# A change to a kernel

A Trainium2 kernel in raw Bass. Each change is traced through the code before it is run; then its result is given, and at the end why.

## The inputs

From the reference program:

~~~python
D_MODEL = 2048
BATCH = 1
SEQ = 256
DEPTH = 2
CHUNK = 64
N_MIXERS = 2
N_A = (DEPTH + N_MIXERS - 1) // N_MIXERS
N_B = DEPTH // N_MIXERS
NORM_EPS = 1e-6
SGU_BLOCK = 128
SGU_WIDTH = 2 * D_MODEL
SGU_GROUPS = 16
SGU_GROUP_DIM = SGU_WIDTH // SGU_GROUPS
MLA_HEADS = 16
Q_LORA_RANK = 448
KV_LORA_RANK = 512
QK_NOPE_DIM = 128
QK_ROPE_DIM = 64
V_HEAD_DIM = 128
MLA_WIDTH = MLA_HEADS * V_HEAD_DIM
ROPE_THETA = 10000.0
Q_BLOCK = 128
DEPTH_2 = 1
HG_HEADS = 8
HG_KDIM = 128
HG_VDIM = 128
HG_QF = HG_HEADS * HG_KDIM
HG_WIDTH = HG_HEADS * HG_VDIM
HG_CHUNK = 64
AT_HEADS = 16
AT_KV_HEADS = 2
AT_HEAD_DIM = 64
AT_GROUP = AT_HEADS // AT_KV_HEADS
AT_WIDTH = AT_HEADS * AT_HEAD_DIM
AT_KV_WIDTH = AT_KV_HEADS * AT_HEAD_DIM
WINDOW = 128
BLOCK = 128
D_FF = 4 * D_MODEL
EPS = 1e-6
SPLIT_SIZES = (HG_QF, HG_QF, HG_WIDTH, HG_WIDTH, AT_WIDTH, AT_KV_WIDTH, AT_KV_WIDTH, D_MODEL, D_MODEL)
D_IN = sum(SPLIT_SIZES)
_drawn_inputs = setup_inputs
def setup_inputs(seed=0):
    out = dict(first_inputs(seed))
    for name, value in second_inputs(seed + 1).items():
        if name != "x":
            out[name + "_2"] = value
    return out
def setup_inputs(seed=0):
    import zlib
    import numpy as np
    out = dict(_drawn_inputs(seed))
    spreads = {}
    factors = {'ada_b': 2.765,
     'sgu_norm_g': 5.411,
     'sgu_b_s': 4.506,
     'mla_q_norm_g': 7.779,
     'mla_kv_norm_g': 3.465,
     'q_norm_2': 3.831,
     'k_norm_2': 5.216,
     'sinks_2': 27.317}
    for name, (base, spread) in spreads.items():
        noise = np.random.default_rng([zlib.crc32(name.encode()), seed]).standard_normal(out[name].shape)
        drawn = base * np.exp(spread * noise) if base else spread * noise
        out[name] = __import__('jax').numpy.asarray(drawn.astype(out[name].dtype))
    for name, factor in factors.items():
        out[name] = (out[name] * factor).astype(out[name].dtype)
    return out
~~~

## The kernel

This version passes the check below. Parts that the changes do not touch are left out, as marked.

~~~python
from contextlib import ExitStack, contextmanager
import concourse.bass as bass
import numpy as np
from concourse import mybir
ALU = mybir.AluOpType
ACT = mybir.ActivationFunctionType
F32 = mybir.dt.float32
F32R = mybir.dt.float32r
BF16 = mybir.dt.bfloat16
U32 = mybir.dt.uint32
AX = mybir.AxisListType.X
P = 128
T = 2
S = 256
D = 2048
KT = D // P
W2 = 4096
NB = 512
EPS = 1e-6
RAWS = 4
CHUNKS = 4
CW = 1024
AHEAD = 3
LAND = 64
MLA_SCALE = (128 + 64) ** -0.5
NEG = -1e30
C_ID, C_TRI, C_ROPE, C_MASK, C_DIST, C_SLOPE, C_END = 0, 128, 256, 512, 896, 1280, 1296
A_C, A_PRE, A_POST, A_MIX, A_FFN, A_KVG, A_ROWS = 0, 16, 48, 80, 96, 112, 116
B_ADA, B_BS, B_QG, B_ROWS = 0, 96, 112, 116
def constants():
    c = np.zeros((P, C_END), np.float32)
    i = np.arange(P)
    c[:, C_ID:C_ID + P] = np.eye(P)
    c[:, C_TRI:C_TRI + P] = (i[:, None] // 64 == i[None, :] // 64) & (i[:, None] <= i[None, :])
    freq = np.float32(10000.0) ** (-np.arange(0, 64, 2, dtype=np.float32) / np.float32(64))
    ang = freq[:, None] * np.arange(S, dtype=np.float32)[None, :]
# ... lines 37 to 49 left out
    def __init__(self, base=0):
        self.base, self.each, self.turn = base, 0, None
    def at(self, more=0):
        v = self.base + more
        return v if self.turn is None else self.turn * self.each + v
class Counts:
    def __init__(self):
        self.by = {k: Count() for k in ("raw", "chunk", "acc", "stg", "tg", "ada", "nrm", "dv", "ac", "po", "head", "swa", "hg", "sq", "kept")}
        self.raw, self.chunk, self.acc, self.stg, self.tg, self.ada, self.nrm, self.dv, self.ac, self.po, self.head, self.swa, self.hg, self.sq, self.kept = self.by.values()
@contextmanager
def turns(eng, n, n_turns, **each):
    start = {k: c.base for k, c in n.by.items()}
    with eng.Fori(0, n_turns) as i:
        for k, c in n.by.items():
            c.each, c.turn = each.get(k, 0), i
        yield i
    wrong = {k: c.base - start[k] for k, c in n.by.items() if c.base - start[k] != c.each and not (k == "raw" and c.base == start[k])}
    assert not wrong, wrong
    for k, c in n.by.items():
        c.turn, c.base = None, start[k] + n_turns * c.each
ADA_HEAD = 32
EARLY = 8
MIXED = 136
STAGED = 2 * 64
def raw_of(chunk):
    g = chunk // 2
    if g < EARLY:
        return 8 * (g // 2 + 1) + g
    return ADA_HEAD + g + (min(g, MIXED) - EARLY) // 2
def build(nc, d, out):
    ctx = ExitStack()
    with ctx:
        def sb(name, shape, dt=F32):
            return ctx.enter_context(nc.sbuf_tensor(name, shape, dt))
        def sem(name):
            return ctx.enter_context(nc.semaphore(name))
# ... lines 86 to 93 left out
        acc = sb("acc", [P, NB])
# ... lines 95 to 104 left out
        with nc.sbuf_tensor("ws", [P, 16, P], F32) as ws, nc.sbuf_tensor("wt", [P, 16, P], F32) as wt:
            pass
        with ExitStack() as over:
            def ov(name, shape):
                return over.enter_context(nc.sbuf_tensor(name, shape, F32))
# ... lines 110 to 118 left out
            h_junk = over.enter_context(nc.sbuf_tensor("h_junk", [P, T, P], BF16))
# ... lines 120 to 127 left out
        h_q, h_f, kdup = h_qf[:, 0, :, :], h_qf[:, 1, :, :], h_qf
        oml, lb = tf[:, :, :].rearrange("p a b -> p (a b)"), stage[:, :, :].rearrange("p a b -> p (a b)")
# ... lines 130 to 138 left out
        ident = cst[:, C_ID:C_ID + P]
        tri = cst[:, C_TRI:C_TRI + P]
        ps = ctx.enter_context(nc.psum_tensor("ps", [P, 8, NB], F32))
        landed = [sem(f"raw_landed{k}") for k in range(RAWS)]
        raw_free, hi_ready, lo_ready, chunk_used = (sem(k) for k in ("raw_free", "hi_ready", "lo_ready", "chunk_used"))
        acc_free, stage_free = sem("acc_free"), sem("stage_free")
        small_landed, x_landed, gain_landed, rows_landed = (sem(k) for k in ("small_landed", "x_landed", "gain_landed", "rows_landed"))
# ... lines 146 to 159 left out
        h_in, h_fg, h_log, h_turned, h_cumk, h_diff, h_exp, h_prod, h_amm, h_am, h_ktk, h_upd, h_st, h_om, h_sq, h_v1, h_sd1, h_done = (
            sem(f"h_{k}") for k in ("in", "fg", "log", "turned", "cumk", "diff", "exp", "prod", "amm", "am", "ktk", "upd", "st", "om", "sq", "v1", "sd1", "done"))
        q_ss, q_sd, q_normed, q_turned, q_kept, q_rows = (sem(k) for k in ("q_ss", "q_sd", "q_normed", "q_turned", "q_kept", "q_rows"))
        stored = sem("stored")
        lb_diff, lb_exp, h_gn, h_kf = (sem(k) for k in ("lb_diff", "lb_exp", "h_gn", "h_kf"))
        wt_zero, h_a_zero = sem("wt_zero"), sem("h_a_zero")
        lb_ready = sem("lb_ready")
        block = ctx.enter_context(nc.Block())
        def kslab(w, r, col, width=NB, kts=4):
            return w.rearrange("(k p) n -> p k n", p=P)[:, kts * r:kts * (r + 1), bass.ds(col, width)]
        def load(sp, n, *parts):
            k = n.raw.base % RAWS
            sp.wait_ge(raw_free, n.raw.at(1))
            for place, source, adds in parts:
                sp.dma_start(place(raw[:, k, :]), source).then_inc(landed[k], adds)
            n.raw.base += 1
        def whole(kts=4, width=NB):
            return lambda s: s[:, 0:kts * width].rearrange("p (k n) -> p k n", k=kts)
        def sp_block(sp, n, w, col, k0=0, slabs=4, ada=None, half=0):
            for g in range(slabs):
                load(sp, n, (whole(), kslab(w, k0 + g, col), LAND))
                if ada is not None and g % 2:
                    load(sp, n, (whole(), kslab(ada[0], 2 * half + g // 2, ada[1]), LAND))
        def sp_pairs(sp, n, w, col, n_turns, k0=0, slabs=4, ada=None):
            per = 8 * slabs // 4 + (4 if ada is not None else 0)
            with turns(sp, n, n_turns, raw=per) as i:
                for b in range(2):
                    a = None if ada is None else (ada[0], i * NB + ada[1])
                    sp_block(sp, n, w, i * (2 * NB) + (col + b * NB), k0, slabs, a, b)
        @block.sync
        def _(sp):
# ... lines 191 to 236 left out
                    q0 = i * (4 * 192) + j * 192
                    load(sp, n,
                         (lambda s: whole()(s)[0:112, :, 0:192], uq[:, :, bass.ds(q0, 192)], 16),
                         (lambda s: whole()(s)[0:112, :, 192:224], uq[:, :, bass.ds(q0 + 160, 32)], 16),
                         (lambda s: whole()(s)[0:112, :, 224:256], uq[:, :, bass.ds(q0 + 128, 32)], 16),
                         (lambda s: whole()(s)[:, :, 256:512], ukv[:, :, bass.ds(i * 1024 + j * 256, 256)], 16))
                    load(sp, n, (whole(), kslab(w, j, i * NB + 1024), LAND))
            sp_pairs(sp, n, d["mla_w_out"][0], 0, 2)
            w = d["w_in_2"][0]
            for b in range(2):
                sp_block(sp, n, w, 4096 + b * NB)
            for g in range(2):
                load(sp, n, (whole(8, 256), kslab(w, g, 5120, 256, 8), LAND))
            wg = w.rearrange("(k p) n -> p k n", p=P)
            for half in range(2):
                with turns(sp, n, 4, raw=8) as i:
                    for g in range(4):
                        c0 = i * P + half * 512
                        load(sp, n, *((lambda s, q=q: whole()(s)[:, :, q * P:(q + 1) * P],
                                       wg[:, 4 * g:4 * g + 4, bass.ds(c0 + q * 1024, P)], 16) for q in range(4)))
                    sp_block(sp, n, w, i * NB + (5376 + half * D))
            for m in ("w_hg_out_2", "w_at_out_2"):
# ... lines 259 to 269 left out
        def hi_next(act, n, ahead=AHEAD):
            q = n.chunk.base + ahead
            r = raw_of(q)
            here = LAND * (r // RAWS + 1)
            if n.raw.turn is not None:
                here = n.raw.turn * (LAND // RAWS * n.raw.each) + here
            act.wait_ge(landed[r % RAWS], here)
            act.wait_ge(chunk_used, n.chunk.at(ahead + 1))
            nc.scalar.activation(hi[:, q % CHUNKS, :], raw[:, r % RAWS, q % 2 * CW:(q % 2 + 1) * CW],
                                 ACT.Copy).then_inc(hi_ready, 1)
        def act_steps(act, n, k, last=False):
            for s in range(k):
                if not last or s < k - AHEAD:
                    hi_next(act, n)
                n.chunk.base += 1
        def act_result(act, n, dst, func=ACT.Copy, aset=None, width=NB):
            act.wait_ge(chunk_used, n.chunk.at(CHUNKS))
            for t in range(T):
                s = n.acc.base // 2 % 2 if aset is None else aset
                if dst is None:
                    act.wait_ge(stage_free, n.stg.at(t + 1))
                to = stage[:, t, :] if dst is None else dst(t)
                nc.scalar.activation(to, ps[:, 2 * s + t, 0:width], func).then_inc(acc_free, 1)
            n.acc.base += 2
            if dst is None:
                n.stg.base += 2
        def mla_out(act, n, i, j):
            act.wait_ge(m_pv, n.head.at(1))
            act.wait_ge(m_rcp, n.head.at())
            for t in range(T):
                nc.scalar.activation(v[:, t, bass.ds(i * NB + (D + j * P), P)], ps[:, 6 + t, 384:512], ACT.Copy,
                                     scale=m_rec[:, t:t + 1]).then_inc(m_out, 1)
        def act_pairs(act, n, n_turns, dst, func=ACT.Copy, raws=8, last=False):
            add = dict(raw=raws, chunk=16, acc=4, stg=0 if dst else 4)
            with turns(act, n, n_turns, **add) as i:
                for b in range(2):
                    act_steps(act, n, 8)
                    act_result(act, n, (lambda t: dst(i, b, t)) if dst else None, func)
        def act_squares(act, n, src):
            for t in range(T):
                one = src(t)
                if n.sq.base or t:
                    act.wait_ge(n_ss, n.sq.base + t)
                nc.scalar.activation(junk[:, 0:one.shape[-1]], one, ACT.Square, accum_out=ss[:, t:t + 1]).then_inc(n_ss, 1)
            n.sq.base += 2
        def act_root(act, n):
            act.wait_ge(n_var, n.nrm.base + 1)
            if n.nrm.base:
                act.wait_ge(n_rstd, n.nrm.base)
            nc.scalar.activation(sd[:, :], var[:, :], ACT.Sqrt).then_inc(n_sd, 1)
            n.nrm.base += 1
        def act_split(act, n, groups, dst, w=P, scale=None, modulated=False, fresh=False):
            for g in range(groups):
                if modulated:
                    n.kept.base += 1
                    act.wait_ge(t_kept, n.kept.base)
                    source = tf[0:w, n.tg.base % 2, :]
                else:
                    act.wait_ge(t_turned, n.tg.base + 1)
                    source = ps[0:w, 4 + n.tg.base % 2, :]
                if g == 0 and not fresh:
                    act.wait_ge(chunk_used, n.chunk.base + CHUNKS)
                if scale is None:
                    ins = nc.scalar.activation(dst[0:w, 2 * g:2 * g + 2, :], source.rearrange("p (k s) -> p k s", k=2), ACT.Copy)
                else:
                    for e in range(2):
                        ins = nc.scalar.activation(dst[0:w, 2 * g + e, :], source[:, e * S:(e + 1) * S], ACT.Copy, scale=scale(2 * g + e))
                ins.then_inc(t_hi, 1)
                n.tg.base += 1
        @block.scalar
        def _(act):
# ... lines 341 to 356 left out
            act.dma_start(y[:, :, :].rearrange("p t n -> p (t n)"),
                          d["sgu_norm_g"][0].partition_broadcast(P)).then_inc(gain_landed, 16)
            for b in range(2):
                act_result(act, n, lambda t: v[:, t, b * NB:(b + 1) * NB], ACT.Gelu)
# ... lines 361 to 384 left out
            act_result(act, n, lambda t: v[:, t, D + 448:D + 960])
            act.wait_ge(acc_free, 4 + n.acc.base)
            act_squares(act, n, lambda t: v[:, t, D:D + 448])
            act_root(act, n)
# ... lines 389 to 414 left out
            act_split(act, n, 8, b_hi)
            act_pairs(act, n, 2, lambda i, b, t: y[:, t, bass.ds(i * (2 * NB) + b * NB, NB)])
            act.wait_ge(acc_free, 4 + n.acc.base)
            act_squares(act, n, lambda t: y[:, t, :])
            act_root(act, n)
            act.wait_ge(x_updated, 2)
            act_squares(act, n, lambda t: x[:, t, :])
            act_root(act, n)
            act_split(act, n, 8, a_hi, scale=lambda k: va[:, A_MIX + k:A_MIX + k + 1])
            for g in range(2):
                act_steps(act, n, 8)
                act_result(act, n, lambda t: y[:, t, g * NB:(g + 1) * NB])
            act_steps(act, n, 4)
            act_result(act, n, lambda t: y[:, t, 2 * NB:2 * NB + 256], width=256)
            rd = [(rows[:, 0:128], "hg_norm_2"), (rows[:, 128:192], "q_norm_2"), (rows[:, 192:256], "k_norm_2"), (rows[:, 256:272], "sinks_2")]
            for place, name in rd:
                act.dma_start(place, d[name][0].partition_broadcast(P)).then_inc(rows_landed, 16)
            act.dma_start(lb[:, :], d["lb_logits_2"][0].partition_broadcast(P)).then_inc(rows_landed, 16)
            act.wait_ge(lb_diff, 1)
            nc.scalar.activation(oml[:, :], oml[:, :], ACT.Exp).then_inc(lb_exp, 1)
            act.wait_ge(q_ss, 1)
            nc.scalar.activation(nrm[:, 1, :, :], nrm[:, 0, :, :], ACT.Sqrt).then_inc(q_sd, 1)
            for half in range(2):
                with turns(act, n, 4, raw=8, chunk=16, acc=4, swa=2, hg=1) as i:
                    for e in range(2):
                        act_steps(act, n, 2)
                        act.wait_ge(w_maxed, n.swa.at(1))
                        for t in range(T):
                            c0, c1 = (0, P) if t == 0 else (P, 3 * P)
                            nc.scalar.activation(swa_s[:, c0:c1], swa_s[:, c0:c1], ACT.Exp, bias=w_nm[:, t:t + 1],
                                                 accum_out=w_sum[:, t:t + 1]).then_inc(w_exped, 1)
                        nc.scalar.activation(w_es[:, :], w_nm[:, :], ACT.Exp,
                                             bias=rows[:, bass.ds(i * 2 + (256 + 8 * half + e), 1)]).then_inc(w_exped, 1)
                        act_steps(act, n, 2)
                        act.wait_ge(w_pv, n.swa.at(1))
# ... lines 450 to 458 left out
                    nc.scalar.activation(h_q[:, :, :], part(0), ACT.Silu).then_inc(h_in, 1)
                    act.wait_ge(h_done, n.hg.at(1))
                    nc.scalar.activation(h_gate[:, :, :], part(3), ACT.Silu).then_inc(h_in, 1)
                    nc.scalar.activation(h_v[:, :, :], part(2), ACT.Copy).then_inc(acc_free, 2)
                    n.acc.base += 2
                    act.wait_ge(h_fg, n.hg.at(1))
# ... lines 465 to 468 left out
                    act.wait_ge(h_diff, n.hg.at(1))
                    nc.scalar.activation(h_e[:, 0, :], h_d[:, 0, :], ACT.Exp).then_inc(h_exp, 1)
                    nc.scalar.activation(h_e[:, 1, :], h_d[:, 0, :], ACT.Exp, scale=-1.0).then_inc(h_exp, 1)
                    nc.scalar.activation(h_e[:, 2, :], h_cum[:, :], ACT.Exp).then_inc(h_exp, 1)
                    nc.scalar.activation(h_e[:, 3, :], h_d[:, 1, :], ACT.Exp, scale=-1.0).then_inc(h_exp, 1)
                    act_steps(act, n, 3)
                    act.wait_ge(h_amm, n.hg.at(1))
# ... lines 476 to 481 left out
                    act.wait_ge(h_v1, n.hg.at(1))
                    nc.scalar.activation(h_n[:, 1, :], h_n[:, 0, :], ACT.Sqrt).then_inc(h_sd1, 1)
                    n.hg.base += 1
                    act_steps(act, n, 1)
# ... lines 486 to 507 left out
        def lo_next(dve, n, ahead=AHEAD):
            q = n.chunk.base + ahead
            r = raw_of(q)
            dve.wait_ge(hi_ready, n.chunk.at(ahead + 1))
            nc.vector.tensor_tensor(lo[:, q % CHUNKS, :], raw[:, r % RAWS, q % 2 * CW:(q % 2 + 1) * CW],
                                    hi[:, q % CHUNKS, :].bitcast(F32), ALU.subtract).then_inc(lo_ready, 1)
            if q % 2:
                raw_done(dve, n)
        def raw_done(dve, n):
            k = n.raw.base % RAWS
            nc.vector.memset(tick[:, k:k + 1], 0.0).then_inc(raw_free, 1)
            n.raw.base += 1
        def then(dve, n, ins):
            ins.then_inc(dv_step, 1)
            n.dv.base += 1
            dve.wait_ge(dv_step, n.dv.at())
        def ada_sum(dve, n, a, acc=acc):
# ... lines 525 to 540 left out
        def ada_keep(dve, n, layer, col):
            dve.wait_ge(ada_summed, n.ada.at(1))
            nc.vector.tensor_copy(mod[:, layer, bass.ds(col, 4)], ps[:, 7, 0:4]).then_inc(ada_kept, 1)
            n.ada.base += 1
        def dve_steps(dve, n, k, last=False, ada=False):
            for s in range(k):
                if not last or s < k - AHEAD:
                    lo_next(dve, n)
                if ada and n.chunk.base % 4 == 0:
                    ada_sum(dve, n, n.chunk.base // 4 % 4)
                n.chunk.base += 1
        def dve_norm(dve, n, width):
            n.sq.base += 2
            dve.wait_ge(n_ss, n.sq.base)
            nc.vector.tensor_scalar(var[:, :], ss[:, :], 1.0 / width, EPS, ALU.mult, ALU.add).then_inc(n_var, 1)
            dve.wait_ge(n_sd, n.nrm.base + 1)
            nc.vector.reciprocal(rstd[:, :], sd[:, :]).then_inc(n_rstd, 1)
            n.nrm.base += 1
            dve.wait_ge(n_rstd, n.nrm.base)
        def dve_split(dve, n, groups, hi_to, lo_to, w=P, scale=None):
            for g in range(groups):
                dve.wait_ge(t_hi, n.tg.base + 1)
                bank = ps[0:w, 4 + n.tg.base % 2, :]
                k = 2 * g
                if scale is None:
                    ins = nc.vector.tensor_tensor(lo_to[0:w, k:k + 2, :], bank.rearrange("p (k s) -> p k s", k=2),
                                                  hi_to[0:w, k:k + 2, :].bitcast(F32), ALU.subtract)
                else:
                    for e in range(2):
                        ins = nc.vector.scalar_tensor_tensor(out=lo_to[0:w, k + e, :], in0=bank[:, e * S:(e + 1) * S], scalar=scale(k + e),
                                                             in1=hi_to[0:w, k + e, :].bitcast(F32), op0=ALU.mult, op1=ALU.subtract)
                ins.then_inc(t_lo, 1)
                n.tg.base += 1
        def dve_split_modulated(dve, n, groups, hi_to, lo_to, scale, shift):
            def rest(g):
                dve.wait_ge(t_hi, g + 1)
                k = 2 * (g - first)
                nc.vector.tensor_tensor(lo_to[:, k:k + 2, :], tf[:, g % 2, :].rearrange("p (k s) -> p k s", k=2),
                                        hi_to[:, k:k + 2, :].bitcast(F32), ALU.subtract).then_inc(t_lo, 1)
# ... lines 580 to 594 left out
        def dve_pairs(dve, n, n_turns, raws=8, stats=None, ada=None):
            add = dict(raw=raws, chunk=16, acc=4, ada=1 if ada else 0, dv=15 if ada else 0)
            with turns(dve, n, n_turns, **add) as i:
                for b in range(2):
                    dve_steps(dve, n, 8, ada=ada is not None)
                    n.acc.base += 2
                    if stats:
                        stats(i, b)
                if ada:
                    ada_keep(dve, n, ada[0], i * 4 + ada[1])
        def norm_x(dve, n):
            dve_norm(dve, n, D)
            for t in range(T):
                nc.vector.tensor_scalar(y[:, t, :], x[:, t, :], rstd[:, t:t + 1], None, ALU.mult).then_inc(n_out, 1)
        def layer_in(dve, n, layer):
            then(dve, n, nc.vector.scalar_tensor_tensor(
                out=hscale[:, :], in0=mod[:, layer, 16:32], scalar=1.0, in1=va[:, A_PRE + 16 * layer:A_PRE + 16 * layer + 16],
                op0=ALU.add, op1=ALU.mult))
            dve_split_modulated(dve, n, 8, a_hi, a_lo, scale=lambda k: hscale[:, k:k + 1], shift=lambda k: mod[:, layer, k:k + 1])
        def layer_out(dve, n, layer):
            dve_norm(dve, n, D)
            dve.wait_ge(gate_rows, layer + 1)
            for t in range(T):
                then(dve, n, nc.vector.scalar_tensor_tensor(out=y[:, t, :], in0=y[:, t, :], scalar=rstd[:, t:t + 1],
                     in1=ps[:, 4:8, :].rearrange("p a b -> p (a b)"), op0=ALU.mult, op1=ALU.mult))
            for t in range(T):
                ins = nc.vector.tensor_tensor(x[:, t, :], x[:, t, :], y[:, t, :], ALU.add)
            ins.then_inc(x_updated, 1)
        def gate_cols(dve, n, layer):
            nc.vector.tensor_tensor(gpost[:, :], mod[:, layer, 32:48], va[:, A_POST + 16 * layer:A_POST + 16 * layer + 16],
                                    ALU.mult).then_inc(gain_cols, 1)
        @block.vector
        def _(dve):
# ... lines 628 to 654 left out
            def stats(block):
                dve.wait_ge(acc_free, n.acc.at(4))
                for t in range(T):
                    nc.vector.bn_stats(cnt[:, t, bass.ds(block, 1), :], v[:, t, bass.ds(block * NB, NB)])\
                        .then_inc(v_ready, 1)
# ... lines 660 to 673 left out
            dve.wait_ge(n_sd, n.nrm.base + 1)
            nc.vector.reciprocal(rstd[:, :], sd[:, :]).then_inc(n_rstd, 1)
            n.nrm.base += 1
            dve.wait_ge(n_rstd, n.nrm.base)
            dve.wait_ge(gain_landed, 32)
            grow = y[:, :, :].rearrange("p t n -> p (t n)")
# ... lines 680 to 714 left out
            dve_steps(dve, n, 2)
            def rotate(bank, c0, to, signal):
                nc.vector.tensor_tensor(m_t[0:64], ps[0:64, bank, c0:c0 + S], cst[0:64, C_ROPE:C_ROPE + S], ALU.mult)
                then(dve, n, nc.vector.tensor_tensor(m_t2[0:64], ps[64:128, bank, c0:c0 + S], cst[64:128, C_ROPE:C_ROPE + S], ALU.mult))
                nc.vector.tensor_tensor(to, m_t[0:64], m_t2[0:64], ALU.add).then_inc(signal, 1)
            dve.wait_ge(chunk_used, n.chunk.base + CHUNKS)
            rotate(6, 0, m_kr[0:64], kr_kept)
            dve_split(dve, n, 2, b_hi, b_lo, 112, scale=lambda k: vb[0:112, B_QG + k:B_QG + k + 1])
            dve_split(dve, n, 2, b_hi[:, 4:8, :], b_lo[:, 4:8, :], scale=lambda k: va[:, A_KVG + k:A_KVG + k + 1])
            def turned(heads):
                dve.wait_ge(m_exped, 2 * heads)
                nc.vector.reciprocal(m_rec, m_sum).then_inc(m_rcp, 1)
                dve.wait_ge(m_turned, heads)
                nc.vector.tensor_copy(m_pt, ps[:, 7, 0:384]).then_inc(m_ptk, 1)
# ... lines 729 to 744 left out
                    n.head.base += 1
                turned(n.head.at())
                n.acc.base += 2
            dve_split(dve, n, 8, b_hi, b_lo)
            gate_cols(dve, n, 1)
            dve_pairs(dve, n, 2)
            layer_out(dve, n, 1)
            norm_x(dve, n)
            dve_split(dve, n, 8, a_hi, a_lo, scale=lambda k: va[:, A_MIX + k:A_MIX + k + 1])
            dve_steps(dve, n, 20)
            n.acc.base += 6
            dve.wait_ge(rows_landed, 80)
            nc.vector.tensor_tensor(oml[:, :], lb[:, :], lb[:, :], ALU.subtract).then_inc(lb_diff, 1)
            dve.wait_ge(lb_exp, 1)
            then(dve, n, nc.vector.reciprocal(lb[:, :], oml[:, :]))
            then(dve, n, nc.vector.tensor_tensor(oml[:, :], oml[:, :], lb[:, :], ALU.mult))
            then(dve, n, nc.vector.tensor_tensor(lb[:, :], oml[:, :], oml[:, :], ALU.subtract))
            nc.vector.tensor_scalar(oml[:, :], lb[:, :], -1.0, 1.0, ALU.mult, ALU.add).then_inc(lb_ready, 1)
            dve.wait_ge(acc_free, n.acc.base + 4)
            then(dve, n, nc.vector.tensor_tensor(v[:, :, 0:1152], y[:, :, 0:1152], y[:, :, 0:1152], ALU.mult))
            for t in range(T):
                ins = nc.vector.tensor_reduce(nrm[:, 0, t, :], v[:, t, 0:1152].rearrange("p (h c) -> p h c", c=64), AX, ALU.add)
            then(dve, n, ins)
            nc.vector.tensor_scalar(nrm[:, 0, :, :], nrm[:, 0, :, :], 1.0 / 64, EPS, ALU.mult, ALU.add).then_inc(q_ss, 1)
            then(dve, n, nc.vector.tensor_scalar(rows[:, 128:192], rows[:, 128:192], 0.125, None, ALU.mult))
            dve.wait_ge(q_sd, 1)
            then(dve, n, nc.vector.reciprocal(nrm[:, 2, :, :], nrm[:, 1, :, :]))
            for t in range(T):
                yh = y[:, t, 0:1152].rearrange("p (h c) -> p h c", c=64)
                then(dve, n, nc.vector.tensor_tensor(yh, yh, nrm[:, 2, t, :].unsqueeze(2).broadcast_to([P, 18, 64]), ALU.mult))
                nc.vector.tensor_tensor(yh[:, 0:16, :], yh[:, 0:16, :], rows[:, 128:192].unsqueeze(1).broadcast_to([P, 16, 64]), ALU.mult).then_inc(q_normed, 1)
                for e in range(2):
                    ins = nc.vector.tensor_tensor(kdup[:, t, :, e * 64:(e + 1) * 64], yh[:, 16:18, :],
                                                  rows[:, 192:256].unsqueeze(1).broadcast_to([P, 2, 64]), ALU.mult)
                    ins.then_inc(q_normed, 1)
                nc.vector.tensor_copy(v_at[:, t, :], y[:, t, 1152:1280]).then_inc(q_normed, 1)
            for g in range(5):
                dve.wait_ge(q_turned, g + 1)
                to = qt_all[:, 2 * g:2 * g + 2, :] if g < 4 else kt_all[:, :, :]
                nc.vector.tensor_copy(to, ps[:, 4 + g % 2, :].rearrange("p (k s) -> p k s", k=2)).then_inc(q_kept, 1)
            for half in range(2):
                with turns(dve, n, 4, raw=8, chunk=16, acc=4, swa=2, hg=1, dv=9) as i:
                    for e in range(2):
                        dve_steps(dve, n, 1)
                        slope = cst[:, bass.ds(i * 2 + (C_SLOPE + 8 * half + e), 1)]
                        sink = rows[:, bass.ds(i * 2 + (256 + 8 * half + e), 1)]
                        dve.wait_ge(w_scored, n.swa.at(2))
                        then(dve, n, nc.vector.scalar_tensor_tensor(out=swa_s[:, :], in0=cst[:, C_DIST:C_DIST + 384], scalar=slope,
                             in1=ps[:, 4, 0:384], op0=ALU.mult, op1=ALU.add))
                        nc.vector.tensor_reduce(w_rec[:, 0:1], swa_s[:, 0:P], AX, ALU.max)
                        then(dve, n, nc.vector.tensor_reduce(w_rec[:, 1:2], swa_s[:, P:3 * P], AX, ALU.max))
# ... lines 796 to 798 left out
                        then(dve, n, nc.vector.tensor_tensor(w_sum[:, :], w_sum[:, :], w_es[:, :], ALU.add))
                        nc.vector.reciprocal(w_rec[:, :], w_sum[:, :]).then_inc(w_rcp, 1)
                        dve.wait_ge(w_turned, n.swa.at(1))
                        nc.vector.tensor_copy(swa_pt[:, :], ps[:, 5, 0:384]).then_inc(w_ptk, 1)
# ... lines 803 to 831 left out
                    dve.wait_ge(h_sq, 2 * n.hg.at(1))
                    nc.vector.tensor_scalar(h_n[:, 0, :], h_n[:, 0, :], 1.0 / P, EPS, ALU.mult, ALU.add).then_inc(h_v1, 1)
                    dve.wait_ge(h_sd1, n.hg.at(1))
                    then(dve, n, nc.vector.reciprocal(h_n[:, 2, :], h_n[:, 1, :]))
                    dve.wait_ge(h_gn, n.hg.at(1))
                    for t in range(T):
                        ins = nc.vector.scalar_tensor_tensor(out=y[:, t, bass.ds(i * P + half * 512, P)], in0=ps[:, 5, t * P:(t + 1) * P],
                                                             scalar=h_n[:, 2, t:t + 1], in1=h_gate[:, t, :], op0=ALU.mult, op1=ALU.mult)
                    ins.then_inc(h_done, 1)
                    n.hg.base += 1
                    dve_steps(dve, n, 1)
# ... lines 843 to 857 left out
        def pool_take(pool, n, op):
            for t in range(T):
                pool.wait_ge(acc_free, n.acc.at(5 + t))
                pool.wait_ge(stage_free, n.stg.at(2))
                op(t).then_inc(stage_free, 1)
                n.stg.base += 1
            n.acc.base += 2
        def pool_pairs(pool, n, n_turns, op):
            with turns(pool, n, n_turns, acc=4, stg=4) as i:
                for b in range(2):
                    pool_take(pool, n, lambda t: op(t, lambda base: bass.ds(i * (2 * NB) + (base + b * NB), NB)))
        def tt(out_, a, b, op):
            return nc.gpsimd.tensor_tensor(out_, a, b, op)
        @block.gpsimd
        def _(pool):
# ... lines 873 to 893 left out
                    pool_pairs(pool, n, 2, lambda t, at: tt(y[:, t, at(0)], y[:, t, at(0)], stage[:, t, :], ALU.add))
            n.acc.base += 4
            with turns(pool, n, 4, acc=2) as i:
                pool.wait_ge(acc_free, n.acc.at(6))
                for t in range(T):
                    o = v[:, t, bass.ds(i * NB + D, NB)]
                    tt(o, o, v[:, t, bass.ds(i * NB, NB)], ALU.mult).then_inc(y_ready, 1)
                n.acc.base += 2
            n.acc.base += 8 + 6
            pool.wait_ge(q_turned, 5)
            nc.gpsimd.memset(h_a[:, :, :], 0.0).then_inc(h_a_zero, 1)
            pool.wait_ge(q_kept, 5)
            pool.wait_ge(lb_ready, 1)
            for half in range(2):
                with turns(pool, n, 4, swa=2, hg=1, po=1, acc=4) as i:
                    pool.wait_ge(w_scored, n.swa.at(1))
                    nc.gpsimd.tensor_copy(qt_cur[:, :], qt_all[:, bass.ds(i + 4 * half, 1), :].rearrange("p a s -> p (a s)")).then_inc(q_cur, 1)
                    n.swa.base += 2
                    cols = bass.ds(i * P + half * 512, P)
                    wide = lambda a: a.unsqueeze(1).broadcast_to([P, T, P])
                    pool.wait_ge(h_in, 3 * n.hg.at() + 1)
                    tt(h_f[:, :, :], h_f[:, :, :], wide(oml[:, cols]), ALU.mult).then_inc(po_step, 1)
                    n.po.base += 1
                    pool.wait_ge(po_step, n.po.at())
                    tt(h_f[:, :, :], h_f[:, :, :], wide(lb[:, cols]), ALU.add).then_inc(h_fg, 1)
                    pool.wait_ge(h_fg, n.hg.at(1))
                    tt(h_k[:, :, :], ones[:, :].unsqueeze(1).broadcast_to([P, T, P]), h_f[:, :, :], ALU.subtract).then_inc(h_kf, 1)
                    pool.wait_ge(h_in, 3 * n.hg.at() + 3)
                    tt(h_gate[:, :, :], h_gate[:, :, :], wide(rows[:, 0:P]), ALU.mult).then_inc(h_gn, 1)
                    n.hg.base += 1
                    n.acc.base += 4
# ... lines 925 to 938 left out
        def three(out_, x_hi, x_lo, w_hi, w_lo, start, stop, weights_first=False):
            mm = nc.tensor.matmul
            if weights_first:
                mm(out_, w_hi, x_hi, start=start, stop=False)
                mm(out_, w_hi, x_lo, start=False, stop=False)
                return mm(out_, w_lo, x_hi, start=False, stop=stop)
            mm(out_, x_hi, w_hi, start=start, stop=False)
            mm(out_, x_hi, w_lo, start=False, stop=False)
            return mm(out_, x_lo, w_hi, start=False, stop=stop)
        def pe_chunk(pe, n, x2, s, k0, kts, width, first, last):
            pe.wait_ge(lo_ready, n.chunk.at(1))
            c = n.chunk.base % CHUNKS
            for t in range(T):
                for j in range(kts):
                    w = slice(j * (CW // kts), j * (CW // kts) + width)
                    ins = three(ps[:, 2 * s + t, 0:width], x2[0][:, k0 + j, t * P:(t + 1) * P], x2[1][:, k0 + j, t * P:(t + 1) * P],
                                hi[:, c, w], lo[:, c, w], first and j == 0, last and j == kts - 1)
            ins.then_inc(chunk_used, 1)
            n.chunk.base += 1
        def pe_block(pe, n, x2, kts=KT, k0=0, step=2, width=NB, extra=None):
            pe.wait_ge(acc_free, n.acc.at(2))
            s = n.acc.base // 2 % 2
            for c in range(kts // step):
                pe_chunk(pe, n, x2, s, k0 + c * step, step, width, c == 0, (c + 1) * step == kts)
                if extra and c in extra:
                    extra[c]()
            n.acc.base += 2
        def pe_ada(pe, n, acc=acc):
            pe.wait_ge(ada_acc, n.ada.at(1))
            pe.wait_ge(ada_kept, n.ada.at(1))
            for q in range(4):
                ins = nc.tensor.matmul(ps[:, 7, q:q + 1], acc[:, q * P:(q + 1) * P], ones[:, :], start=True, stop=True)
            ins.then_inc(ada_summed, 1)
            n.ada.base += 1
        def pe_pairs(pe, n, x2, n_turns, ada=False):
            with turns(pe, n, n_turns, chunk=16, acc=4, ada=int(ada)):
                pe_block(pe, n, x2)
                pe_block(pe, n, x2, extra={6: lambda: pe_ada(pe, n)} if ada else None)
        def pe_turn(pe, n, groups, src, w=P, modulated=False, wait=True):
            for g in range(groups):
                if g >= 2 and modulated:
                    pe.wait_ge(t_kept, n.kept.base - 1)
                elif g >= 2:
                    pe.wait_ge(t_lo, n.tg.base - 1)
                n.kept.base += int(modulated)
                for e in range(2):
                    for t in range(T):
                        a = src(t, 2 * g + e)
                        ins = nc.tensor.transpose(ps[0:w, 4 + n.tg.base % 2, e * S + t * P:e * S + (t + 1) * P], a, ident)
                ins.then_inc(t_turned, 1)
                n.tg.base += 1
            if wait:
                pe.wait_ge(t_lo, n.tg.base)
        def pe_gate_rows(pe, layer):
            pe.wait_ge(gain_cols, layer + 1)
            for k in range(KT):
                ins = nc.tensor.matmul(ps[:, 4 + k // 4, k % 4 * P:(k % 4 + 1) * P], gpost[:, k:k + 1].broadcast_to([P, P]), ident,
                                       start=True, stop=True)
            ins.then_inc(gate_rows, 1)
        def cols(buf, k0=0):
            return lambda t, k: buf[:, t, k0 + k * P:k0 + (k + 1) * P]
        @block.tensor
        def _(pe):
            n = Counts()
            mm = nc.tensor.matmul
            A, B = (a_hi, a_lo), (b_hi, b_lo)
# ... lines 1005 to 1064 left out
            with turns(pe, n, 4, chunk=16, acc=2, head=4):
                def values():
                    pe.wait_ge(m_ptk, n.head.at())
                    mm(ps[:, 6, 384:512], m_pt[:, 0:P], m_v[:, 0, :], start=True, stop=True)
                    mm(ps[:, 7, 384:512], m_pt[:, P:2 * P], m_v[:, 0, :], start=True, stop=False)
                    mm(ps[:, 7, 384:512], m_pt[:, 2 * P:3 * P], m_v[:, 1, :], start=False, stop=True).then_inc(m_pv, 1)
                def turn():
                    pe.wait_ge(m_exped, 2 * n.head.at())
                    for k in range(3):
                        ins = nc.tensor.transpose(ps[:, 7, k * P:(k + 1) * P], m_s[:, k * P:(k + 1) * P], ident)
                    ins.then_inc(m_turned, 1)
                for j in range(4):
# ... lines 1077 to 1094 left out
                    else:
                        pe.wait_ge(acc_free, n.acc.at(4))
                    pe_chunk(pe, n, A, 0, 4 * j, 2, NB, j == 0, False)
                    if j:
# ... lines 1099 to 1108 left out
                turn()
                values()
                n.acc.base += 2
            pe.wait_ge(y_ready, 8)
            pe_turn(pe, n, 8, cols(v, D))
            pe_pairs(pe, n, B, 2)
            pe_gate_rows(pe, 1)
            pe.wait_ge(n_out, 6)
            pe_turn(pe, n, 8, cols(y))
            pe_block(pe, n, A)
            pe_block(pe, n, A)
            pe_block(pe, n, A, step=4, width=256)
            pe.wait_ge(q_normed, 8)
            for g in range(5):
                if g >= 2:
                    pe.wait_ge(q_kept, g - 1)
                for e in range(2):
                    for t in range(T):
                        a = y[:, t, (2 * g + e) * P:(2 * g + e + 1) * P] if g < 4 else kdup[:, t, e, :]
                        ins = nc.tensor.transpose(ps[:, 4 + g % 2, e * S + t * P:e * S + (t + 1) * P], a, ident)
                ins.then_inc(q_turned, 1)
            pe.wait_ge(q_kept, 5)
            pe.wait_ge(h_a_zero, 1)
            for half in range(2):
                with turns(pe, n, 4, chunk=16, acc=4, swa=2, hg=1):
                    def w_scores(e):
                        if e == 0:
                            pe.wait_ge(q_cur, n.hg.at(1))
                        r = slice(64 * e, 64 * e + 64)
                        mm(ps[:, 4, 0:P], qt_cur[r, 0:P], kt_all[r, half, 0:P], start=True, stop=True)
                        mm(ps[:, 4, P:3 * P], qt_cur[r, P:S], kt_all[r, half, :], start=True, stop=True).then_inc(w_scored, 1)
                    def w_turn():
                        pe.wait_ge(w_exped, 3 * n.swa.at(1))
                        for k in range(3):
                            ins = nc.tensor.transpose(ps[:, 5, k * P:(k + 1) * P], swa_s[:, k * P:(k + 1) * P], ident)
                        ins.then_inc(w_turned, 1)
                    def w_values():
                        pe.wait_ge(w_ptk, n.swa.at(1))
                        pe.wait_ge(w_out, 2 * n.swa.at(1))
                        vv = [v_at[:, t, 64 * half:64 * half + 64] for t in range(T)]
                        mm(ps[:, 6, 0:64], swa_pt[:, 0:P], vv[0], start=True, stop=True)
                        mm(ps[:, 6, 64:128], swa_pt[:, P:2 * P], vv[0], start=True, stop=False)
                        mm(ps[:, 6, 64:128], swa_pt[:, 2 * P:3 * P], vv[1], start=False, stop=True).then_inc(w_pv, 1)
                        n.swa.base += 1
# ... lines 1153 to 1164 left out
                    def h_pairs():
                        pe.wait_ge(h_prod, n.hg.at(1))
                        for t in range(T):
                            q = slice(t * P, (t + 1) * P)
                            mm(ps[:, 6, q], h_e[:, 1, q], h_e[:, 0, q], start=True, stop=True)
                        for t in range(T):
                            ins = nc.tensor.transpose(ps[:, 7, t * P:(t + 1) * P], h_e[:, 3, t * P:(t + 1) * P], ident)
                        ins.then_inc(h_amm, 1)
                    def h_states():
                        pe.wait_ge(h_ktk, n.hg.at(1))
                        pe.wait_ge(h_am, n.hg.at(1))
                        for o, t, j in ((ps[:, 7, 256:384], 0, 0), (ps[:, 6, 256:384], 0, 1), (ps[:, 7, 384:512], 1, 0)):
                            r = slice(64 * j, 64 * j + 64)
                            ins = mm(o, h_kt[r, t, :], h_v[r, t, :], start=True, stop=True)
                        ins.then_inc(h_upd, 1)
# ... lines 1180 to 1190 left out
                    n.hg.base += 1
            pe.wait_ge(h_done, 1 + 8)
            pe.wait_ge(w_out, 2 + 32)
            pe_turn(pe, n, 4, cols(y))
# ... lines 1195 to 1208 left out
INPUTS = ["x", "c", "ada_w", "ada_b", "pre_g", "post_g", "sgu_w_in", "sgu_norm_g", "sgu_w_s", "sgu_b_s", "sgu_w_out",
# ... lines 1210 to 1212 left out
def kernel(**inputs):
# ... lines 1214 to 1220 left out
    for name, a in arrays.items():
        d[name[3:]] = nc.dram_tensor(name, a.shape, mybir.dt.from_np(a.dtype), kind="ExternalInput").ap()
    out = nc.dram_tensor("out", (1, S, D), F32, kind="ExternalOutput").ap()
# ... lines 1224 to 1227 left out
~~~

## The check

Each version is built for the chip and then run in the instruction-level simulator with its race detector on. The run must end, and the outputs must be finite and agree with the reference within bounds. A version can fail by a data race, a semaphore race, a deadlock, NaN or inf, wrong values, a read of memory that it has not written, or a refusal by the build. The simulator fills memory that was never written with NaN and refuses most reads of bytes that still belong to an earlier tile.

## Change 1, to the kernel above

~~~diff
--- before.py
+++ after.py
@@ -24,6 +24,7 @@
 LAND = 64
 MLA_SCALE = (128 + 64) ** -0.5
 NEG = -1e30
+HEADS = ((16, 18), (0, 8), (8, 16))
 C_ID, C_TRI, C_ROPE, C_MASK, C_DIST, C_SLOPE, C_END = 0, 128, 256, 512, 896, 1280, 1296
 A_C, A_PRE, A_POST, A_MIX, A_FFN, A_KVG, A_ROWS = 0, 16, 48, 80, 96, 112, 116
 B_ADA, B_BS, B_QG, B_ROWS = 0, 96, 112, 116
@@ -243,10 +244,10 @@
                     load(sp, n, (whole(), kslab(w, j, i * NB + 1024), LAND))
             sp_pairs(sp, n, d["mla_w_out"][0], 0, 2)
             w = d["w_in_2"][0]
+            for g in range(2):
+                load(sp, n, (whole(8, 256), kslab(w, g, 5120, 256, 8), LAND))
             for b in range(2):
                 sp_block(sp, n, w, 4096 + b * NB)
-            for g in range(2):
-                load(sp, n, (whole(8, 256), kslab(w, g, 5120, 256, 8), LAND))
             wg = w.rearrange("(k p) n -> p k n", p=P)
             for half in range(2):
                 with turns(sp, n, 4, raw=8) as i:
@@ -421,19 +422,26 @@
             act_squares(act, n, lambda t: x[:, t, :])
             act_root(act, n)
             act_split(act, n, 8, a_hi, scale=lambda k: va[:, A_MIX + k:A_MIX + k + 1])
-            for g in range(2):
-                act_steps(act, n, 8)
-                act_result(act, n, lambda t: y[:, t, g * NB:(g + 1) * NB])
-            act_steps(act, n, 4)
-            act_result(act, n, lambda t: y[:, t, 2 * NB:2 * NB + 256], width=256)
             rd = [(rows[:, 0:128], "hg_norm_2"), (rows[:, 128:192], "q_norm_2"), (rows[:, 192:256], "k_norm_2"), (rows[:, 256:272], "sinks_2")]
             for place, name in rd:
                 act.dma_start(place, d[name][0].partition_broadcast(P)).then_inc(rows_landed, 16)
-            act.dma_start(lb[:, :], d["lb_logits_2"][0].partition_broadcast(P)).then_inc(rows_landed, 16)
-            act.wait_ge(lb_diff, 1)
-            nc.scalar.activation(oml[:, :], oml[:, :], ACT.Exp).then_inc(lb_exp, 1)
-            act.wait_ge(q_ss, 1)
-            nc.scalar.activation(nrm[:, 1, :, :], nrm[:, 0, :, :], ACT.Sqrt).then_inc(q_sd, 1)
+            act.dma_start(lb, d["lb_logits_2"][0].partition_broadcast(P)).then_inc(rows_landed, 16)
+            def head_roots(k):
+                h0, h1 = HEADS[k]
+                act.wait_ge(q_ss, k + 1)
+                nc.scalar.activation(nrm[:, 1, :, h0:h1], nrm[:, 0, :, h0:h1], ACT.Sqrt).then_inc(q_sd, 1)
+            act_steps(act, n, 4)
+            act_result(act, n, lambda t: y[:, t, 2 * NB:2 * NB + 256], width=256)
+            for g in range(2):
+                act_steps(act, n, 4)
+                head_roots(g)
+                act_steps(act, n, 2)
+                if g == 0:
+                    act.wait_ge(lb_diff, 1)
+                    nc.scalar.activation(oml, oml, ACT.Exp).then_inc(lb_exp, 1)
+                act_steps(act, n, 2)
+                act_result(act, n, lambda t: y[:, t, g * NB:(g + 1) * NB])
+            head_roots(2)
             for half in range(2):
                 with turns(act, n, 4, raw=8, chunk=16, acc=4, swa=2, hg=1) as i:
                     for e in range(2):
@@ -751,38 +759,68 @@
             layer_out(dve, n, 1)
             norm_x(dve, n)
             dve_split(dve, n, 8, a_hi, a_lo, scale=lambda k: va[:, A_MIX + k:A_MIX + k + 1])
-            dve_steps(dve, n, 20)
-            n.acc.base += 6
+            def head_squares(k):
+                h0, h1 = HEADS[k]
+                dve.wait_ge(acc_free, n.acc.base + 4)
+                sq = v[:, :, W2 - NB:W2 - NB + 64 * (h1 - h0)]
+                then(dve, n, nc.vector.tensor_tensor(sq, y[:, :, 64 * h0:64 * h1], y[:, :, 64 * h0:64 * h1], ALU.mult))
+                for t in range(T):
+                    ins = nc.vector.tensor_reduce(nrm[:, 0, t, h0:h1], sq[:, t, :].rearrange("p (h c) -> p h c", c=64), AX, ALU.add)
+                then(dve, n, ins)
+                nc.vector.tensor_scalar(nrm[:, 0, :, h0:h1], nrm[:, 0, :, h0:h1], 1.0 / 64, EPS, ALU.mult, ALU.add).then_inc(q_ss, 1)
+            def head_norms(k):
+                h0, h1 = HEADS[k]
+                dve.wait_ge(q_sd, k + 1)
+                then(dve, n, nc.vector.reciprocal(nrm[:, 2, :, h0:h1], nrm[:, 1, :, h0:h1]))
+                for t in range(T):
+                    yh = y[:, t, 64 * h0:64 * h1].rearrange("p (h c) -> p h c", c=64)
+                    ins = nc.vector.tensor_tensor(yh, yh, nrm[:, 2, t, h0:h1].unsqueeze(2).broadcast_to([P, h1 - h0, 64]), ALU.mult)
+                then(dve, n, ins)
+                for t in range(T):
+                    yh = y[:, t, 64 * h0:64 * h1].rearrange("p (h c) -> p h c", c=64)
+                    if k:
+                        ins = nc.vector.tensor_tensor(yh, yh, rows[:, 128:192].unsqueeze(1).broadcast_to([P, 8, 64]), ALU.mult)
+                    else:
+                        for e in range(2):
+                            nc.vector.tensor_tensor(kdup[:, t, :, e * 64:(e + 1) * 64], yh,
+                                                    rows[:, 192:256].unsqueeze(1).broadcast_to([P, 2, 64]), ALU.mult)
+                        ins = nc.vector.tensor_copy(v_at[:, t, :], y[:, t, 1152:1280])
+                ins.then_inc(q_normed, 1)
+            def heads_kept(first, last):
+                for g in range(first, last):
+                    dve.wait_ge(q_turned, g + 1)
+                    to = qt_all[:, 2 * g - 2:2 * g, :] if g else kt_all[:, :, :]
+                    nc.vector.tensor_copy(to, ps[:, 4 + g % 2, :].rearrange("p (k s) -> p k s", k=2)).then_inc(q_kept, 1)
             dve.wait_ge(rows_landed, 80)
-            nc.vector.tensor_tensor(oml[:, :], lb[:, :], lb[:, :], ALU.subtract).then_inc(lb_diff, 1)
+            then(dve, n, nc.vector.tensor_scalar(rows[:, 128:192], rows[:, 128:192], 0.125, None, ALU.mult))
+            nc.vector.tensor_tensor(oml, lb, lb, ALU.subtract).then_inc(lb_diff, 1)
+            dve_steps(dve, n, 4)
+            n.acc.base += 2
+            dve_steps(dve, n, 2)
+            head_squares(0)
+            dve_steps(dve, n, 2)
+            head_norms(0)
+            dve_steps(dve, n, 2)
             dve.wait_ge(lb_exp, 1)
-            then(dve, n, nc.vector.reciprocal(lb[:, :], oml[:, :]))
-            then(dve, n, nc.vector.tensor_tensor(oml[:, :], oml[:, :], lb[:, :], ALU.mult))
-            then(dve, n, nc.vector.tensor_tensor(lb[:, :], oml[:, :], oml[:, :], ALU.subtract))
-            nc.vector.tensor_scalar(oml[:, :], lb[:, :], -1.0, 1.0, ALU.mult, ALU.add).then_inc(lb_ready, 1)
-            dve.wait_ge(acc_free, n.acc.base + 4)
-            then(dve, n, nc.vector.tensor_tensor(v[:, :, 0:1152], y[:, :, 0:1152], y[:, :, 0:1152], ALU.mult))
-            for t in range(T):
-                ins = nc.vector.tensor_reduce(nrm[:, 0, t, :], v[:, t, 0:1152].rearrange("p (h c) -> p h c", c=64), AX, ALU.add)
-            then(dve, n, ins)
-            nc.vector.tensor_scalar(nrm[:, 0, :, :], nrm[:, 0, :, :], 1.0 / 64, EPS, ALU.mult, ALU.add).then_inc(q_ss, 1)
-            then(dve, n, nc.vector.tensor_scalar(rows[:, 128:192], rows[:, 128:192], 0.125, None, ALU.mult))
-            dve.wait_ge(q_sd, 1)
-            then(dve, n, nc.vector.reciprocal(nrm[:, 2, :, :], nrm[:, 1, :, :]))
-            for t in range(T):
-                yh = y[:, t, 0:1152].rearrange("p (h c) -> p h c", c=64)
-                then(dve, n, nc.vector.tensor_tensor(yh, yh, nrm[:, 2, t, :].unsqueeze(2).broadcast_to([P, 18, 64]), ALU.mult))
-                nc.vector.tensor_tensor(yh[:, 0:16, :], yh[:, 0:16, :], rows[:, 128:192].unsqueeze(1).broadcast_to([P, 16, 64]), ALU.mult).then_inc(q_normed, 1)
-                for e in range(2):
-                    ins = nc.vector.tensor_tensor(kdup[:, t, :, e * 64:(e + 1) * 64], yh[:, 16:18, :],
-                                                  rows[:, 192:256].unsqueeze(1).broadcast_to([P, 2, 64]), ALU.mult)
-                    ins.then_inc(q_normed, 1)
-                nc.vector.tensor_copy(v_at[:, t, :], y[:, t, 1152:1280]).then_inc(q_normed, 1)
-            for g in range(5):
-                dve.wait_ge(q_turned, g + 1)
-                to = qt_all[:, 2 * g:2 * g + 2, :] if g < 4 else kt_all[:, :, :]
-                nc.vector.tensor_copy(to, ps[:, 4 + g % 2, :].rearrange("p (k s) -> p k s", k=2)).then_inc(q_kept, 1)
+            then(dve, n, nc.vector.reciprocal(lb, oml))
+            then(dve, n, nc.vector.tensor_tensor(oml, oml, lb, ALU.mult))
+            then(dve, n, nc.vector.tensor_tensor(lb, oml, oml, ALU.subtract))
+            nc.vector.tensor_scalar(oml, lb, -1.0, 1.0, ALU.mult, ALU.add).then_inc(lb_ready, 1)
+            dve_steps(dve, n, 2)
+            n.acc.base += 2
+            dve_steps(dve, n, 2)
+            head_squares(1)
+            dve_steps(dve, n, 2)
+            head_norms(1)
+            dve_steps(dve, n, 3)
+            heads_kept(0, 3)
+            dve_steps(dve, n, 1)
+            n.acc.base += 2
+            head_squares(2)
+            head_norms(2)
             for half in range(2):
+                if half:
+                    heads_kept(3, 5)
                 with turns(dve, n, 4, raw=8, chunk=16, acc=4, swa=2, hg=1, dv=9) as i:
                     for e in range(2):
                         dve_steps(dve, n, 1)
@@ -900,11 +938,11 @@
                     tt(o, o, v[:, t, bass.ds(i * NB, NB)], ALU.mult).then_inc(y_ready, 1)
                 n.acc.base += 2
             n.acc.base += 8 + 6
-            pool.wait_ge(q_turned, 5)
+            pool.wait_ge(q_turned, 1)
             nc.gpsimd.memset(h_a[:, :, :], 0.0).then_inc(h_a_zero, 1)
-            pool.wait_ge(q_kept, 5)
             pool.wait_ge(lb_ready, 1)
             for half in range(2):
+                pool.wait_ge(q_kept, (3, 5)[half])
                 with turns(pool, n, 4, swa=2, hg=1, po=1, acc=4) as i:
                     pool.wait_ge(w_scored, n.swa.at(1))
                     nc.gpsimd.tensor_copy(qt_cur[:, :], qt_all[:, bass.ds(i + 4 * half, 1), :].rearrange("p a s -> p (a s)")).then_inc(q_cur, 1)
@@ -1115,21 +1153,26 @@
             pe_gate_rows(pe, 1)
             pe.wait_ge(n_out, 6)
             pe_turn(pe, n, 8, cols(y))
+            def heads_turned(first, last):
+                pe.wait_ge(q_normed, 2 if first == 0 else 3)
+                for g in range(first, last):
+                    if g >= 2:
+                        pe.wait_ge(q_kept, g - 1)
+                    for e in range(2):
+                        for t in range(T):
+                            a = y[:, t, (2 * g - 2 + e) * P:(2 * g - 1 + e) * P] if g else kdup[:, t, e, :]
+                            ins = nc.tensor.transpose(ps[:, 4 + g % 2, e * S + t * P:e * S + (t + 1) * P], a, ident)
+                    ins.then_inc(q_turned, 1)
+            pe_block(pe, n, A, step=4, width=256)
             pe_block(pe, n, A)
-            pe_block(pe, n, A)
-            pe_block(pe, n, A, step=4, width=256)
-            pe.wait_ge(q_normed, 8)
-            for g in range(5):
-                if g >= 2:
-                    pe.wait_ge(q_kept, g - 1)
-                for e in range(2):
-                    for t in range(T):
-                        a = y[:, t, (2 * g + e) * P:(2 * g + e + 1) * P] if g < 4 else kdup[:, t, e, :]
-                        ins = nc.tensor.transpose(ps[:, 4 + g % 2, e * S + t * P:e * S + (t + 1) * P], a, ident)
-                ins.then_inc(q_turned, 1)
-            pe.wait_ge(q_kept, 5)
+            pe_block(pe, n, A, extra={5: lambda: heads_turned(0, 3)})
+            pe.wait_ge(q_kept, 3)
             pe.wait_ge(h_a_zero, 1)
             for half in range(2):
+                if half:
+                    pe.wait_ge(h_done, n.hg.at(1))
+                    heads_turned(3, 5)
+                    pe.wait_ge(q_kept, 5)
                 with turns(pe, n, 4, chunk=16, acc=4, swa=2, hg=1):
                     def w_scores(e):
                         if e == 0:
~~~

### Trace

1. Hunks in order.
 - `HEADS`: the head ranges (16,18), (0,8), (8,16).
 - SP: the two 256-wide slabs at column 5120 load before the two 512-wide blocks.
 - Scalar: `rows`/`lb` DMAs come first; narrow block first; `head_roots(k)` and the Exp of `oml` sit between steps (`nrm`, `q_ss`, `q_sd`, `lb_diff`, `lb_exp`).
 - Vector: `head_squares`, `head_norms`, `heads_kept` spread over the 20 steps; scratch moves to `v[:, :, 3584:...]`; `q_normed` now counts to 3.
 - GpSimd: `h_a` memset after `q_turned` 1; `q_kept` 3 or 5 per half.
 - Tensor: narrow block first, `heads_turned(0,3)` after chunk c=5 of the last block, `heads_turned(3,5)` between halves; banks 4 and 5.

2. Slab order. SP sends 2 narrow slabs, then 4+4 wide. A narrow slab is 8×256 = 2048 columns, two 1024-wide chunks, as is a wide one (4×512). `pe_block(..., step=4, width=256)` takes 4 chunks of 4×256, and `act_result(..., width=256)` comes first too. All engines take the blocks in one order, and `n.acc.base // 2 % 2` picks the same set on both sides. Consistent.

3. Can the early DMAs overwrite live bytes? `lb` is `stage`, `oml` is `tf`. The scalar queue has already passed `act.wait_ge(x_updated, 2)`; GpSimd's last printed use of `stage` precedes the second mixer's counts, and `n.acc.base += 8 + 6` uses none. The split just before reads `ps`, since `modulated` is false. Vector waits `rows_landed` 80, all five DMAs of 16, before touching `rows` or `lb`. The DMAs depend on nothing later, so Vector's wait ends. Ordered.

4. Deadlock in the first 12 steps? Chunks are numbered from 0 here, lookahead 3, and `chunk_used` is primed with 4: scalar step b makes hi b+3 and needs chunks below b used. Narrow: scalar runs steps 0..3, then its result needs chunks 0..3. Vector runs steps 0..5, giving lo through 8, and `head_squares(0)` waits for two `acc_free` increments. Scalar steps 4..7 need chunks through 6 used, whose lo exists. Then `head_roots(0)` meets `q_ss` 1. Vector steps 6,7 need hi through 10, made before `head_roots(0)`; `head_norms(0)` then meets `q_sd` 1. Scalar steps 8,9 need chunk 8, whose lo came from Vector step 5. `lb_diff` was raised before Vector's first step; Exp raises `lb_exp`. Vector steps 8,9 need hi 12, made before the Exp. No cycle.

5. Steps 10..19. Scalar steps 10,11, then the result of chunks 4..11. Vector steps 10..13, then `head_squares(1)` at `acc.base` +4. Scalar steps 12..15 need chunk 14 used; Vector step 13 already gave lo 16. `head_roots(1)`, then Vector steps 14,15, which need hi 18, made at scalar step 15. `head_norms(1)` gives `q_normed` 2.

6. The Tensor insertion: c=5 of the last block is chunk 4+8+5 = 17. Vector's three steps are 16..18; step 18 needs hi 21, from scalar step 18, which needs chunks through 17 used. Chunk 17 precedes the insertion, and its lo came from Vector step 14. So Vector reaches `heads_kept(0, 3)` without chunk 18. Tensor makes groups 0 and 1, waits `q_kept` 1 for group 2, and Vector gives it. Only scalar step 19 and Vector step 19 need chunk 18, both after the transposes. One Vector step more before `heads_kept` would have cycled; as written it closes.

7. Operands. Group 0 reads `kdup` into `kt_all`; group 1 reads y columns 0:256 into `qt_all` 0..1; group 2 reads 256:512 into 2..3; groups 3 and 4 read 512:1024 into 4..7. `HEADS[1]` covers 0:512 and `HEADS[2]` 512:1024; the waits 2 and 3 on `q_normed` match. The first half reads `qt_all` 0..3, covered by `q_kept` 3; the second 4..7, by 5.

8. Vector chains. `sq` is at most 512 wide, ending at 4096. Its former bytes, the MLA output, were transposed with `t_lo` waited before. The product is waited through `then`, as is the second reduce; ScalarE/VectorE queues are strict FIFO by the Trainium skill's PSUM page, so that wait also covers the first reduce. Is the FIFO alone trusted for visibility? The vector page warns that the DRAIN does not protect a same-engine read; here a semaphore stands between each writer and its reader. In `head_norms` the reciprocal and the in-place products with `nrm` are waited, and the `rows` scaling is waited before it; the last operation raises `q_normed` after both t. `nrm` slices are disjoint between ranges. The query width 8×64 matches its broadcast; the key width is 2×64. Operands are SBUF fp32.

9. PSUM banks. Group 2 rewrites bank 4 after `q_kept` 1 while Vector may read bank 5. The accumulators use banks 0..3. Half 0 starts after `q_kept` 3, so banks 4 and 5 have been read.

10. Half boundary. `n.hg.at(1)` outside the loop is 4+1 = 5; the final `1 + 8` shows one primed increment, so 5 means four heads finished. Vector raises `h_done` after reading bank 5, and its score and `swa_pt` reads precede that. Group 3 goes to bank 5, group 4 to bank 4; the omitted head lines have scalar work that `h_sq` and `h_sd1` join before `h_done`. Could the tail block? Vector's last step needs scalar step 15 of that turn, hence chunk 14, while Tensor only waits after all its chunks. `heads_kept(3, 5)` then answers `q_turned`; GpSimd and Tensor continue on `q_kept` 5.

11. Does half 0 overwrite queries not yet transposed? Vector writes `y` at `i * P + half * 512`, so 0:512, after `q_turned` 3. Half 1 writes 512:1024 after `q_turned` 5. The attention output's destination is in omitted lines; two 1024-wide results leave columns past 1024 or another buffer, and the key/value columns there were consumed by `head_norms(0)`.

12. Overlays. `kdup` is `h_qf`; the first `h_q` write follows a projection that Tensor issues after transposing `kdup`. `h_a` is cleared after `q_turned` 1, when the MLA work is over; its exact placement is in omitted lines. `pe.wait_ge(h_a_zero, 1)` still guards its use, and `lb_ready` its neighbours `oml` and `lb`.

13. No fault follows from the printed lines. The riskiest new access is the second-half transpose into bank 5 between loops, closed by `pe.wait_ge(h_done, n.hg.at(1))`; the tightest wait is the insertion after chunk 17, closed by Vector stopping at three steps. The residual doubt is an unseen overlay. The forecast is a pass.

Verdict before the run: it passes the check (chance of passing: 86 in 100).

### Result

The version passed the check.

## Why change 1 passed

A near version failed with a data race:

~~~text
PsumBankConflict: PSUM bank conflict (core 0): PE WRITE(ps) and the earlier Activation READ(ps) both use PSUM bank 5, partitions 0-31, and nothing orders them: the earlier instruction is Activation instruction #875 and engine PE is only synchronized with Activation instructions through #871.
Prior Instruction I-3943 : ACT Activation out=[dt.bfloat16@h_junk_set+128:[[256, 128], [1, 128]], dt.float32@h_n_set+1:[[6, 128], [1, 1]]] in=[dt.float32@ps_set+2688:[[4096, 128], [1, 128]], 0, 1, 0] func=ActivationFunctionType.Square  update:S[h_sq]++1
[cut]
~~~

From that version to this one:

~~~diff
--- before.py
+++ after.py
@@ -1171,4 +1171,5 @@
             for half in range(2):
                 if half:
+                    pe.wait_ge(h_done, n.hg.at(1))
                     heads_turned(3, 5)
                     pe.wait_ge(q_kept, 5)
~~~

The change moves transposes of groups 3 and 4 between the two half-loops. `4 + g % 2` sends group 3 to bank 5, which the last head of the first half still uses. The near version lacks only `pe.wait_ge(h_done, n.hg.at(1))`. There PE's write meets "Activation READ(ps)", I-3943, a Square reading offset 2688 = 5·512 + 128, that is bank 5 at t = 1, and raising `h_sq`. PE was synchronized only through Activation #871; the read is #875.

The wait restores the order by a chain. Vector waits `h_sq` at `2 * n.hg.at(1)`, later reads bank 5 into `y`, then raises `h_done`. After four turns `n.hg.at(1)` is 5: four heads plus one primed increment, as the scalar queue's first `h_done` wait at 1 and the final `1 + 8` show. So both the Squares and Vector's own reads of bank 5 are finished.

The deciding rule is in the message and on the Trainium skill's PSUM page: two engines must not use one bank and quadrant at once. The kernel before the change made all five groups before the halves, so no head was then using bank 5.

The other tight place, transposing after chunk 17, holds because Vector stops at step 18 before `heads_kept(0, 3)`.

The trace in hindsight. Step 10 decided it: `h_done` at 5 covers Vector's bank-5 reads and the scalar work joined through `h_sq`. That scalar work stood in left-out lines; the near version's message confirms a Square on bank 5.

Step 6 has one false phrase, "Only scalar step 19 and Vector step 19 need chunk 18": the last scalar `act_result` waits for all 20 chunks, and `head_squares(2)` waits for that result. Neither the transposes nor `heads_kept(0, 3)` waits for these, so the step's conclusion stands.

Steps 11 and 12 left the attention output's destination and the placement of `h_a` open, the first with a guess about columns past 1024. The pass shows that neither brought a fault in the simulator; the lines themselves stay unprinted, and the chip was not run.

To carry over. When PSUM transposes are moved to a point between loops that use the same banks, check that the writing engine waits on a semaphore raised after every other engine's last read of that bank, reads joined indirectly through another engine included.
